# A change to a kernel

A Trainium2 kernel in raw Bass for eight cores. Each change is traced through the code before it is run; then its result is given, and at the end why.

## The reference

~~~python
import jax, jax.numpy as jnp
from jax import lax
import numpy as np
D_MODEL = 1024
BATCH = 16
SEQ = 2048
DEPTH = 2
N_MIXERS = 2
N_HGRN_LAYERS = (DEPTH + N_MIXERS - 1) // N_MIXERS
N_CONV_LAYERS = DEPTH // N_MIXERS
MEM_LEN = 256
HGRN_HEADS = 8
HGRN_DIM = D_MODEL // HGRN_HEADS
HGRN_CHUNK = 64
CONV_WIDTH = 31
XATTN_HEADS = 4
XATTN_DIM = D_MODEL // XATTN_HEADS
D_FF = 2816
RMS_EPS = 1e-6
LN_EPS = 1e-5
kernel_name = "hgrn2_conformer_conv_interleaved_macaron_memxattn"
def rms_norm(x, g):
    xf = x.astype(jnp.float32)
    y = xf * lax.rsqrt(jnp.mean(xf * xf, axis=-1, keepdims=True) + RMS_EPS)
    return (y * g.astype(jnp.float32)).astype(x.dtype)
def layer_norm(x, g, b):
    xf = x.astype(jnp.float32)
    mu = jnp.mean(xf, axis=-1, keepdims=True)
    var = jnp.mean(jnp.square(xf - mu), axis=-1, keepdims=True)
    y = (xf - mu) * lax.rsqrt(var + LN_EPS)
    return (y * g.astype(jnp.float32) + b.astype(jnp.float32)).astype(x.dtype)
def swiglu_ffn(h, w_in, w_out):
    gate, up = jnp.split(h @ w_in, 2, axis=-1)
    return (jax.nn.silu(gate) * up) @ w_out
def hgrn2_mixer(h, w_in, head_norm, w_out, lb):
    B, S, D = h.shape
    n_chunks = S // HGRN_CHUNK
    f32 = jnp.float32
    q, f, i, g = jnp.split(h @ w_in, 4, axis=-1)
    q = jax.nn.silu(q.astype(f32))
    ff = f.astype(f32)
    lbf = lb.astype(f32)
    log_forget = jnp.log(lbf + (1.0 - lbf) * jax.nn.sigmoid(ff))
    k = (1.0 - lbf) * jax.nn.sigmoid(-ff)
    v = i.astype(f32)
    def to_chunks(t):
        return t.reshape(B, n_chunks, HGRN_CHUNK, HGRN_HEADS, HGRN_DIM).transpose(1, 0, 3, 2, 4)
    causal = jnp.tril(jnp.ones((HGRN_CHUNK, HGRN_CHUNK), dtype=bool))
    def chunk_step(state, inp):
        qb, kb, vb, gb = inp
        G = jnp.cumsum(gb, axis=2)
        o_inter = jnp.einsum('bhtk,bhkv->bhtv', qb * jnp.exp(G), state)
        diff = G[:, :, :, None, :] - G[:, :, None, :, :]
        decay = jnp.exp(jnp.where(causal[None, None, :, :, None], diff, -jnp.inf))
        scores = jnp.einsum('bhtk,bhsk,bhtsk->bhts', qb, kb, decay)
        o_intra = jnp.einsum('bhts,bhsv->bhtv', scores, vb)
        G_last = G[:, :, -1:, :]
        k_dec = kb * jnp.exp(G_last - G)
        new_state = state * jnp.exp(G_last[:, :, 0, :, None]) + jnp.einsum('bhsk,bhsv->bhkv', k_dec, vb)
        return new_state, o_inter + o_intra
    state0 = jnp.zeros((B, HGRN_HEADS, HGRN_DIM, HGRN_DIM), f32)
    _, o = lax.scan(chunk_step, state0, (to_chunks(q), to_chunks(k), to_chunks(v), to_chunks(log_forget)))
    o = o.transpose(1, 0, 3, 2, 4).reshape(B, S, HGRN_HEADS, HGRN_DIM).astype(h.dtype)
    o = rms_norm(o, head_norm.reshape(HGRN_HEADS, HGRN_DIM)).reshape(B, S, D)
    o = o * jax.nn.silu(g)
    return o @ w_out
def conformer_conv_mixer(h, w_in, b_in, dw, dw_b, ln_g, ln_b, w_out, b_out):
    D = h.shape[-1]
    a, gate = jnp.split(h @ w_in + b_in, 2, axis=-1)
    u = a * jax.nn.sigmoid(gate)
    u = lax.conv_general_dilated(
        u, dw.astype(u.dtype)[:, None, :], window_strides=(1,),
        padding=[(CONV_WIDTH - 1, 0)],
        dimension_numbers=('NWC', 'WIO', 'NWC'), feature_group_count=D) + dw_b
    u = jax.nn.silu(layer_norm(u, ln_g, ln_b))
    return u @ w_out + b_out
def memory_cross_attention(h, mem_n, wq, wkv, wo):
    B, S, D = h.shape
    q = (h @ wq).reshape(B, S, XATTN_HEADS, XATTN_DIM)
    k, v = jnp.split(mem_n @ wkv, 2, axis=-1)
    k = k.reshape(B, MEM_LEN, XATTN_HEADS, XATTN_DIM)
    v = v.reshape(B, MEM_LEN, XATTN_HEADS, XATTN_DIM)
    s = jnp.einsum('bshd,bmhd->bhsm', q, k).astype(jnp.float32) * (XATTN_DIM ** -0.5)
    p = jax.nn.softmax(s, axis=-1).astype(v.dtype)
    o = jnp.einsum('bhsm,bmhd->bshd', p, v).reshape(B, S, D)
    return o @ wo
def setup_inputs(seed: int = 0) -> dict:
    key = jax.random.key(seed)
    ks = iter(jax.random.split(key, 40))
    D, F, L = D_MODEL, D_FF, DEPTH
    nA, nB = N_HGRN_LAYERS, N_CONV_LAYERS
    def w(shape, fan_in):
        return jax.random.normal(next(ks), shape, jnp.float32) * (fan_in ** -0.5)
    def gain(shape):
        return 1.0 + 0.02 * jax.random.normal(next(ks), shape, jnp.float32)
    def bias(shape):
        return 0.02 * jax.random.normal(next(ks), shape, jnp.float32)
    return {
        "x": jax.random.normal(next(ks), (BATCH, SEQ, D), jnp.float32),
        "mem": jax.random.normal(next(ks), (BATCH, MEM_LEN, D), jnp.float32),
        "ffn1_norm": gain((L, D)),
        "ffn1_w_in": w((L, D, 2 * F), D),
        "ffn1_w_out": w((L, F, D), F),
        "mix_norm": gain((L, D)),
        "hgrn_w_in": w((nA, D, 4 * D), D),
        "hgrn_head_norm": gain((nA, D)),
        "hgrn_w_out": w((nA, D, D), D),
        "hgrn_lb_logits": 0.1 * jax.random.normal(next(ks), (nA + 1, D), jnp.float32),
        "conv_w_in": w((nB, D, 2 * D), D),
        "conv_b_in": bias((nB, 2 * D)),
        "conv_dw": w((nB, CONV_WIDTH, D), CONV_WIDTH),
        "conv_dw_b": bias((nB, D)),
        "conv_ln_g": gain((nB, D)),
        "conv_ln_b": bias((nB, D)),
        "conv_w_out": w((nB, D, D), D),
        "conv_b_out": bias((nB, D)),
        "xattn_norm": gain((L, D)),
        "xattn_wq": w((L, D, D), D),
        "xattn_wkv": w((L, D, 2 * D), D),
        "xattn_wo": w((L, D, D), D),
        "ffn2_norm": gain((L, D)),
        "ffn2_w_in": w((L, D, 2 * F), D),
        "ffn2_w_out": w((L, F, D), F),
        "mem_norm": gain((D,)),
        "final_norm": gain((D,)),
    }
def reference(x, mem, ffn1_norm, ffn1_w_in, ffn1_w_out, mix_norm,
              hgrn_w_in, hgrn_head_norm, hgrn_w_out, hgrn_lb_logits,
              conv_w_in, conv_b_in, conv_dw, conv_dw_b, conv_ln_g, conv_ln_b, conv_w_out, conv_b_out,
              xattn_norm, xattn_wq, xattn_wkv, xattn_wo,
              ffn2_norm, ffn2_w_in, ffn2_w_out, mem_norm, final_norm):
    mem_n = rms_norm(mem, mem_norm)
    lower_bounds = jnp.cumsum(jax.nn.softmax(hgrn_lb_logits.astype(jnp.float32), axis=0), axis=0)
    h = x
    for layer in range(DEPTH):
        h = h + 0.5 * swiglu_ffn(rms_norm(h, ffn1_norm[layer]), ffn1_w_in[layer], ffn1_w_out[layer])
        hn = rms_norm(h, mix_norm[layer])
        j = layer // N_MIXERS
        if layer % N_MIXERS == 0:
            mixed = hgrn2_mixer(hn, hgrn_w_in[j], hgrn_head_norm[j], hgrn_w_out[j], lower_bounds[j])
        else:
            mixed = conformer_conv_mixer(hn, conv_w_in[j], conv_b_in[j], conv_dw[j], conv_dw_b[j],
                                         conv_ln_g[j], conv_ln_b[j], conv_w_out[j], conv_b_out[j])
        h = h + mixed.astype(h.dtype)
        h = h + memory_cross_attention(rms_norm(h, xattn_norm[layer]), mem_n,
                                       xattn_wq[layer], xattn_wkv[layer], xattn_wo[layer])
        h = h + 0.5 * swiglu_ffn(rms_norm(h, ffn2_norm[layer]), ffn2_w_in[layer], ffn2_w_out[layer])
    return rms_norm(h, final_norm)
~~~

## The kernel

This version passes the check below. Parts that the changes do not touch are left out, as marked.

~~~python
import math
import numpy as np
import concourse.bass as bass
import concourse.mybir as mybir
from concourse.bass_utils import run_bass_kernel_spmd
F32 = mybir.dt.float32
BF16 = mybir.dt.bfloat16
AF = mybir.ActivationFunctionType
ALU = mybir.AluOpType
D = 1024
KC = 8
FF = 2816
FC = 22
MEM = 256
CW = 31
PAD = 32
N_CORES = 8
RMS_EPS = 1e-6
LN_EPS = 1e-5
PG = 256
SPAN = 200
KEEP = 2
ENGS = ("pe", "act", "dve", "pool", "sp")
TABLES = {AF.Silu: 1, AF.Sigmoid: 2, AF.Tanh: 1, AF.Exp: 3, AF.Ln: 3, AF.Sqrt: 4}
def cols(ap):
    n = 1
    for s in ap.shape[1:]:
        n *= s
    return n
def narrow(*aps):
    return all(a.dtype == BF16 for a in aps)
def onchip(*aps):
    return not any("PSUM" in str(a.space).upper() for a in aps)
class Meter:
    def __init__(self):
        self.busy = 0.0
        self.late = 0.0
        self.table = 0
    def _set(self, busy, late, table=0):
        self.busy, self.late, self.table = busy, late, table
    def matmul(self, out, lhsT, rhs, start, stop):
        k = 4.0 if rhs.dtype == F32 else 1.0
        self._set(max(60.0, k * cols(rhs) * 0.4167 + 4), 230.0)
    def transpose(self, out, in_, identity):
        k = 4.0 if in_.dtype == F32 else 1.0
        self._set(max(60.0, k * in_.shape[0] * 0.4167 + 8), 230.0)
    def activation(self, out, in_, func, bias=0.0, scale=1.0, accum_out=None):
        p = sum(0.0 if type(a) in (int, float) else 93.0 for a in (bias, scale))
        q = 0.0 if accum_out is None else 190.0
        self._set(90 + p + q + 0.833 * cols(in_), 180.0, TABLES.get(func, 0))
    def _dve(self, n, rate, fixed=160.0):
        self._set(fixed + n * rate, 90.0)
    def tensor_tensor(self, out, in0, in1, op):
        self._dve(cols(out), 0.52 if narrow(out, in0, in1) else 1.04)
    def scalar_tensor_tensor(self, out, in0, scalar, in1, op0, op1):
        self._dve(cols(out), 1.04, 120.0 if cols(out) <= 128 else 160.0)
    def tensor_scalar(self, out, in0, scalar1, scalar2, op0, op1=None):
        two = 0.5 if onchip(out, in0) else 1.0
        self._dve(cols(out), 1.04 * two * (0.5 if narrow(out, in0) else 1.0))
    def tensor_copy(self, out, in_):
        two = 0.5 if onchip(out, in_) else 1.0
        self._dve(cols(out), 1.04 * two * (0.5 if narrow(out, in_) else 1.0))
    def reciprocal(self, out, in_):
        self._dve(cols(out), 6.25)
    def tensor_tensor_scan(self, out, data0, data1, initial, op0, op1):
        self._dve(cols(out), 2.12)
    def tensor_reduce(self, out, in_, op, axis):
        self._dve(cols(in_), 1.04)
    def memset(self, ap, value):
        self._dve(cols(ap), 0.52)
    def affine_select(self, out, in_, pattern, compare_op, fill, base, channel_multiplier):
        self._dve(cols(out), 1.04)
    def dma_start(self, out, in_, allow_slow_non_contiguous=False):
        n = out.shape[0] * cols(out)
        self._set(60.0, 2000.0 + n * 4 / 230.0)
class Heap:
    def __init__(self):
        self.a = []
    def push(self, x):
        a = self.a
        a.append(x)
        i = len(a) - 1
        while i:
            j = (i - 1) >> 1
            if a[j] <= x:
                break
            a[i] = a[j]
            i = j
        a[i] = x
# ... lines 90 to 108 left out
class Prog:
    def __init__(self):
        self.ops = []
        self.last_w = {}
        self.readers = {}
        self.groups = []
        self.place = []
        self.meter = Meter()
    def bank(self, pin=False):
        self.groups.append([])
        self.place.append(0)
        return len(self.groups) - 1
    def unpin(self, b):
        pass
    def op(self, eng, fn, reads=(), writes=(), dma=False):
        idx = len(self.ops)
        deps = set()
        for k in reads:
            w = self.last_w.get(k)
            if w is not None:
                deps.add(w)
        for k in writes:
            w = self.last_w.get(k)
            if w is not None:
                deps.add(w)
            deps.update(self.readers.get(k, ()))
        for k in reads:
            self.readers.setdefault(k, []).append(idx)
        opens = -1
        for k in writes:
            self.last_w[k] = idx
            self.readers[k] = []
        for k in set(reads) | set(writes):
            if k[0] == "ps":
                if not self.groups[k[1]]:
                    opens = k[1]
                self.groups[k[1]].append(idx)
        deps.discard(idx)
        m = self.meter
        fn(m)
        busy, late = m.busy, m.late
        if dma and eng == "pool":
            busy = 900.0
        elif eng == "pool":
            busy *= 2.0
        self.ops.append(dict(eng=eng, fn=fn, deps=deps, dma=dma, signal=False, busy=busy, late=late, table=m.table, opens=opens))
        return idx
# ... lines 156 to 159 left out
        after = [[] for _ in range(n)]
# ... lines 161 to 173 left out
        at = [0.0] * n
# ... lines 175 to 264 left out
    def emit(self, sems, dma_sems):
# ... lines 266 to 275 left out
        half = len(dma_sems) // 2
# ... lines 277 to 290 left out
        def semobj(s):
            return dma_sems[s[1]] if s[0] == "dma" else sems[s[1]]
        def run(eng_name, eng):
            waited = {}
            for o in per_eng[eng_name]:
# ... lines 296 to 307 left out
                for s, v in sorted(need.items()):
                    if waited.get(s, 0) >= v:
                        continue
                    eng.wait_ge(semobj(s), v)
                    waited[s] = v
                ins = o["fn"](eng)
# ... lines 314 to 317 left out
            for o in per_eng[eng_name]:
                if o["dma"]:
                    s = o["sem"]
                    if waited.get(s, 0) < o["val"]:
                        eng.wait_ge(semobj(s), o["val"])
                        waited[s] = o["val"]
        return run
class ABuf:
    def __init__(self, arena, off_bytes, n, dtype):
        esz = 4 if dtype == F32 else 2
        assert off_bytes % 4 == 0
        nb = n * esz
        assert nb % 4 == 0
        self.off = off_bytes
        self.esz = esz
        self.n = n
        a = arena[:, off_bytes // 4:(off_bytes + nb) // 4]
        self.ap = a if dtype == F32 else a.bitcast(BF16)
        assert tuple(self.ap.shape) == (128, n), (self.ap.shape, n)
    def keys(self, lo=0, hi=None):
        hi = self.n if hi is None else hi
        b0 = self.off + lo * self.esz
        b1 = self.off + hi * self.esz
        return [("pg", i) for i in range(b0 // PG, (b1 - 1) // PG + 1)]
class Carver:
    def __init__(self, arena, nbytes):
        self.arena = arena
        self.nbytes = nbytes
        self.off = 0
    base = 0
    def reset(self):
        self.off = self.base
    def take(self, n, dtype):
        esz = 4 if dtype == F32 else 2
        nb = (n * esz + PG - 1) // PG * PG
        assert self.off + nb <= self.nbytes, ("arena overflow", self.off, nb, self.nbytes)
        b = ABuf(self.arena, self.off, n, dtype)
        self.off += nb
        return b
def build(T=2048, NSEQ=2, stages=None, dump=None):
    NT = T // 128
    NB = T // 512
    ALL = ["ffn1_0", "mix_0", "xattn_0", "ffn2_0", "ffn1_1", "mix_1", "xattn_1", "ffn2_1", "final"]
    stages = ALL if stages is None else stages
    nc = bass.Bass("TRN2", target_bir_lowering=False)
    def din(name, shape):
        return nc.dram_tensor(name, list(shape), F32, kind="ExternalInput").ap()
# ... lines 365 to 388 left out
    y_d = nc.dram_tensor("y", [NSEQ, T, D], F32, kind="ExternalOutput").ap()
    dbg_d = nc.dram_tensor("dbg", [128, 8, 512], F32, kind="ExternalOutput").ap() if dump is not None else None
    HNT_B = KC * T * 2
    ARENA_B = HNT_B + 87 * 1024
    from contextlib import ExitStack
    es = ExitStack()
    with es:
        def sb(name, shape, dt):
            return es.enter_context(nc.sbuf_tensor(name, list(shape), dt))
        h = sb("h", [128, NT, D], F32)
        arena = sb("arena", [128, ARENA_B // 4], F32)
        gB = sb("gB", [128, 2, D], F32)
        hn_tok = sb("hn_tok", [128, 2, D], BF16)
# ... lines 402 to 413 left out
        ps = es.enter_context(nc.psum_tensor("ps", [128, 8, 512], F32))
        sems = {e: es.enter_context(nc.semaphore("s_" + e)) for e in ENGS}
        dma_sems = [es.enter_context(nc.semaphore("dq%d" % i)) for i in range(24)]
        block = es.enter_context(nc.Block())
        P = Prog()
        CV = Carver(arena, ARENA_B)
        CV.base = HNT_B
        hnT_buf = ABuf(arena, 0, KC * T, BF16)
        hnT = hnT_buf.ap.rearrange("p (c t) -> p c t", t=T)
        memt_buf = ABuf(arena, ARENA_B - 8192, 2 * D, F32)
        memt = memt_buf.ap.rearrange("p (t d) -> p t d", d=D)
        dwtok_buf = ABuf(arena, ARENA_B - 8192 - 4096, D, F32)
        dwtok = dwtok_buf.ap[0:CW, :]
        V_LB, V_OML, V_NOML, V_HN, V_BA, V_BG, V_DWB, V_LNG, V_LNB, V_L0, V_L1, V_BT, V_NH, V_LC = range(14)
        def psk(b):
            return [("ps", b)]
        def psb(b):
            return ps[:, P.place[b], :]
        def psb16(b):
            return ps[:, P.place[b], :].bitcast(BF16)
        def load_x_tile(sq, tt, eng="sp"):
            P.op(eng, lambda e: e.dma_start(out=h[:, tt, :], in_=x_d[sq, tt * 128:(tt + 1) * 128, :]), writes=[("h", tt)], dma=True)
        for tt in range(4):
            load_x_tile(0, tt)
# ... lines 438 to 446 left out
        def load_vec(slot, src):
            P.op("sp", lambda e: e.dma_start(out=vecs[:, slot, :], in_=src.rearrange("(c p) -> p c", p=128), allow_slow_non_contiguous=True), writes=[("vec", slot)], dma=True)
        def load_vectors():
# ... lines 450 to 457 left out
            P.op("dve", lambda e: e.tensor_tensor(out=vecs[:, V_LB, :], in0=vecs[:, V_L0, :], in1=vecs[:, V_L1, :], op=ALU.subtract), reads=[("vec", V_L0), ("vec", V_L1)], writes=[("vec", V_LB)])
            P.op("act", lambda e: e.activation(out=vecs[:, V_LB, :], in_=vecs[:, V_LB, :], func=AF.Sigmoid), reads=[("vec", V_LB)], writes=[("vec", V_LB)])
            P.op("dve", lambda e: e.tensor_scalar(out=vecs[:, V_OML, :], in0=vecs[:, V_LB, :], scalar1=-1.0, scalar2=1.0, op0=ALU.mult, op1=ALU.add), reads=[("vec", V_LB)], writes=[("vec", V_OML)])
            P.op("dve", lambda e: e.tensor_scalar(out=vecs[:, V_NH, :], in0=vecs[:, V_OML, :], scalar1=-0.5, scalar2=None, op0=ALU.mult), reads=[("vec", V_OML)], writes=[("vec", V_NH)])
            P.op("dve", lambda e: e.tensor_tensor(out=vecs[:, V_BT, :], in0=vecs[:, V_LB, :], in1=vecs[:, V_NH, :], op=ALU.subtract), reads=[("vec", V_LB), ("vec", V_NH)], writes=[("vec", V_BT)])
            P.op("act", lambda e: e.activation(out=vecs[:, V_LC, :], in_=vecs[:, V_OML, :], func=AF.Ln, scale=0.5), reads=[("vec", V_OML)], writes=[("vec", V_LC)])
            P.op("sp", lambda e: e.dma_start(out=dwtok[:], in_=cv_dw_d[0]), writes=dwtok_buf.keys(), dma=True)
            b0 = P.bank()
# ... lines 466 to 468 left out
        def load_gain(slot, src):
            P.op("sp", lambda e: e.dma_start(out=gB[:, slot, :], in_=src.partition_broadcast(128)), writes=[("gB", slot)], dma=True)
        gslot = [0]
        def norm_stats(src_tile_ap, col, rkeys):
            P.op("act", lambda e: e.activation(out=junk[:], in_=src_tile_ap, func=AF.Square, accum_out=stat[:, 0, col:col + 1]), reads=rkeys, writes=[("ss", col), "junk"])
        def norm_rstd(n):
            P.op("act", lambda e: e.activation(out=stat[:, 1, 0:n], in_=stat[:, 0, 0:n], func=AF.Sqrt, bias=RMS_EPS, scale=1.0 / D), reads=[("ss", c) for c in range(n)], writes=["sd"])
            P.op("dve", lambda e: e.reciprocal(out=stat[:, 2, 0:n], in_=stat[:, 1, 0:n]), reads=["sd"], writes=["rstd"])
        def begin_norm(gain_src):
            g = gslot[0] % 2
            gslot[0] += 1
            load_gain(g, gain_src)
            return g
        def block_rstd(blk):
            c0 = blk * 4
            for tt in range(c0, c0 + 4):
                norm_stats(h[:, tt, :], tt, [("h", tt)])
            P.op("act", lambda e: e.activation(out=stat[:, 1, c0:c0 + 4], in_=stat[:, 0, c0:c0 + 4], func=AF.Sqrt, bias=RMS_EPS, scale=1.0 / D), reads=[("ss", c) for c in range(c0, c0 + 4)], writes=[("sd", blk)])
            P.op("dve", lambda e: e.reciprocal(out=stat[:, 2, c0:c0 + 4], in_=stat[:, 1, c0:c0 + 4]), reads=[("sd", blk)], writes=[("rstd", blk)])
        def norm_block(blk, g, skip_rstd=False):
            if not skip_rstd:
                block_rstd(blk)
            for tt in range(blk * 4, blk * 4 + 4):
                s = tt % 2
                P.op("dve", lambda e, tt=tt, s=s: e.scalar_tensor_tensor(out=hn_tok[:, s, :], in0=h[:, tt, :], scalar=stat[:, 2, tt:tt + 1], in1=gB[:, g, :], op0=ALU.mult, op1=ALU.mult),
                     reads=[("h", tt), ("rstd", blk), ("gB", g)], writes=[("hn_tok", s)])
                b = P.bank()
                for c in range(KC):
                    P.op("pe", lambda e, c=c, s=s, b=b: e.transpose(out=psb16(b)[:, c * 128:(c + 1) * 128], in_=hn_tok[:, s, c * 128:(c + 1) * 128], identity=ident[:]),
                         reads=[("hn_tok", s), "ident"], writes=psk(b))
                eng = "act" if tt % 2 == 0 else "dve"
                if eng == "act":
                    fn = lambda e, tt=tt, b=b: e.activation(out=hnT[:, :, tt * 128:(tt + 1) * 128], in_=psb16(b).rearrange("p (c t) -> p c t", t=128), func=AF.Copy)
                else:
                    fn = lambda e, tt=tt, b=b: e.tensor_copy(out=hnT[:, :, tt * 128:(tt + 1) * 128], in_=psb16(b).rearrange("p (c t) -> p c t", t=128))
                P.op(eng, fn, reads=psk(b), writes=[k for c in range(KC) for k in hnT_buf.keys(c * T + tt * 128, c * T + (tt + 1) * 128)])
        fin_stage = [ABuf(arena, ARENA_B - 16384 + i * 4096, D, F32) for i in range(4)]
        fin_i = [0]
        def final_block(blk, g, sq_i):
            for tt in range(blk * 4, blk * 4 + 4):
                fs = fin_stage[fin_i[0] % 4]
                fin_i[0] += 1
                norm_stats(h[:, tt, :], tt, [("h", tt)])
                P.op("act", lambda e, tt=tt: e.activation(out=stat[:, 1, tt:tt + 1], in_=stat[:, 0, tt:tt + 1], func=AF.Sqrt, bias=RMS_EPS, scale=1.0 / D), reads=[("ss", tt)], writes=[("sdt", tt), ("sd", blk)])
                P.op("dve", lambda e, tt=tt: e.reciprocal(out=stat[:, 2, tt:tt + 1], in_=stat[:, 1, tt:tt + 1]), reads=[("sdt", tt), ("sd", blk)], writes=[("rt", tt), ("rstd", blk)])
                P.op("dve", lambda e, tt=tt, fs=fs: e.scalar_tensor_tensor(out=fs.ap, in0=h[:, tt, :], scalar=stat[:, 2, tt:tt + 1], in1=gB[:, g, :], op0=ALU.mult, op1=ALU.mult),
                     reads=[("h", tt), ("rt", tt), ("rstd", blk), ("gB", g)], writes=fs.keys())
                P.op("sp", lambda e, tt=tt, fs=fs: e.dma_start(out=y_d[sq_i, tt * 128:(tt + 1) * 128, :], in_=fs.ap), reads=fs.keys(), writes=[("y", sq_i, tt)], dma=True)
                if sq_i + 1 < NSEQ:
                    load_x_tile(sq_i + 1, tt)
        def hnT_keys(blk):
            if blk not in hk_cache:
                hk_cache[blk] = [k for c in range(KC) for k in hnT_buf.keys(c * T + blk * 512, c * T + (blk + 1) * 512)]
            return hk_cache[blk]
        hk_cache = {}
        def wload(dst_ap, src_ap, wkeys):
            P.op("pool", lambda e: e.dma_start(out=dst_ap, in_=src_ap), writes=wkeys, dma=True)
        def add_to_h(tt, half, b):
            P.op("dve", lambda e: e.tensor_tensor(out=h[:, tt, half * 512:(half + 1) * 512], in0=psb(b), in1=h[:, tt, half * 512:(half + 1) * 512], op=ALU.add),
                 reads=psk(b) + [("h", tt)], writes=[("h", tt)])
        def emit_ffn(which, layer, hook, middle=None, lead=None):
            win = ffn_win_d[which][layer]
            wout = ffn_wout_d[which][layer]
            CV.reset()
            NS = 3
            wi = [CV.take(KC * 512, BF16) for _ in range(NS)]
            wo = [CV.take(2 * D, BF16) for _ in range(NS)]
            sg = [CV.take(512, BF16) for _ in range(2)]
            act = [CV.take(2 * 512, BF16) for _ in range(3)]
            NG = FC // 2
            def load_group(g):
                s = g % NS
                wiv = wi[s].ap.rearrange("p (a k n) -> p a k n", a=2, n=256)
                f0 = g * 256
                wload(wiv[:, 0], win[:, f0:f0 + 256].rearrange("(k p) n -> p k n", p=128), wi[s].keys(0, KC * 256))
                wload(wiv[:, 1], win[:, FF + f0:FF + f0 + 256].rearrange("(k p) n -> p k n", p=128), wi[s].keys(KC * 256, 2 * KC * 256))
                wload(wo[s].ap.rearrange("p (j n) -> p j n", n=D), wout[f0:f0 + 256, :].rearrange("(j p) n -> p j n", p=128), wo[s].keys())
            load_group(0)
            if lead is not None:
                lead()
            load_group(1)
            ai = [0]
            pending = [None]
            def gateup(g, blk, a):
                s = g % NS
                wiv = wi[s].ap.rearrange("p (a k n) -> p a k n", a=2, n=256)
                actv = act[a].ap.rearrange("p (j n) -> p j n", n=512)
                for j in range(2):
                    bg = P.bank()
                    bu = P.bank()
                    for (bb, ga) in ((bg, 0), (bu, 1)):
                        for k in range(KC):
                            P.op("pe", lambda e, bb=bb, ga=ga, k=k, j=j: e.matmul(psb(bb), lhsT=wiv[:, ga, k, j * 128:(j + 1) * 128], rhs=hnT[:, k, blk * 512:(blk + 1) * 512], start=(k == 0), stop=(k == KC - 1)),
                                 reads=wi[s].keys(ga * KC * 256, (ga + 1) * KC * 256) + hnT_keys(blk), writes=psk(bb))
                    P.op("act", lambda e, bg=bg, j=j: e.activation(out=sg[j].ap, in_=psb(bg), func=AF.Silu), reads=psk(bg), writes=sg[j].keys())
                    P.op("dve", lambda e, bu=bu, j=j: e.tensor_tensor(out=actv[:, j, :], in0=psb(bu), in1=sg[j].ap, op=ALU.mult),
                         reads=psk(bu) + sg[j].keys(), writes=act[a].keys(j * 512, (j + 1) * 512))
            def outproj(g, blk, a):
                s = g % NS
                wov = wo[s].ap.rearrange("p (j n) -> p j n", n=D)
                actv = act[a].ap.rearrange("p (j n) -> p j n", n=512)
                for t4 in range(4):
                    tt = blk * 4 + t4
                    for half in range(2):
                        bo = P.bank()
                        for j in range(2):
                            P.op("pe", lambda e, bo=bo, j=j, t4=t4, half=half: e.matmul(psb(bo), lhsT=actv[:, j, t4 * 128:(t4 + 1) * 128], rhs=wov[:, j, half * 512:(half + 1) * 512], start=(j == 0), stop=(j == 1)),
                                 reads=act[a].keys() + wo[s].keys(), writes=psk(bo))
                        P.op("dve", lambda e, bo=bo, tt=tt, half=half: e.scalar_tensor_tensor(out=h[:, tt, half * 512:(half + 1) * 512], in0=psb(bo), scalar=0.5, in1=h[:, tt, half * 512:(half + 1) * 512], op0=ALU.mult, op1=ALU.add),
                             reads=psk(bo) + [("h", tt)], writes=[("h", tt)])
            TAIL = 2
            units = [(g, blk) for g in range(NG - TAIL) for blk in range(NB)]
            units += [(g, blk) for blk in range(NB) for g in range(NG - TAIL, NG)]
            for i, (g, blk) in enumerate(units):
                a = ai[0] % 3
                ai[0] += 1
                gateup(g, blk, a)
                if pending[0] is not None:
                    outproj(*pending[0])
                    if pending[0][0] == NG - 1:
                        hook(pending[0][1])
                pending[0] = (g, blk, a)
                if blk == 0 and g + 2 < NG and g < NG - TAIL:
                    load_group(g + 2)
                if middle is not None and i == 5 * NB:
                    middle()
            outproj(*pending[0])
            hook(pending[0][1])
        def emit_xattn(layer, hook):
            wq_d = xa_wq_d[layer]
            wkv_d = xa_wkv_d[layer]
            wo_d = xa_wo_d[layer]
            CV.reset()
            wq = CV.take(KC * D, BF16)
            wo = CV.take(KC * D, BF16)
            wkv = [CV.take(KC * 512, BF16) for _ in range(2)]
            kT = CV.take(KC * MEM, BF16)
            vsb = CV.take(2 * D, BF16)
            qT = CV.take(KC * 512, BF16)
            oT = CV.take(KC * 512, BF16)
            expT = [CV.take(2 * 512, BF16) for _ in range(2)]
            rB = [CV.take(512, F32) for _ in range(2)]
            wqv = wq.ap.rearrange("p (f k n) -> p f k n", f=2, n=512)
            wov = wo.ap.rearrange("p (f k n) -> p f k n", f=2, n=512)
            kTv = kT.ap.rearrange("p (c m) -> p c m", m=MEM)
            vv = vsb.ap.rearrange("p (t n) -> p t n", n=D)
            qTv = qT.ap.rearrange("p (c n) -> p c n", n=512)
            oTv = oT.ap.rearrange("p (c n) -> p c n", n=512)
            def load_kvblk(i):
                wload(wkv[i % 2].ap.rearrange("p (k n) -> p k n", n=512), wkv_d[:, i * 512:(i + 1) * 512].rearrange("(k p) n -> p k n", p=128), wkv[i % 2].keys())
            load_kvblk(0)
            load_kvblk(1)
            for hf in range(2):
                wload(wqv[:, hf], wq_d[:, hf * 512:(hf + 1) * 512].rearrange("(k p) n -> p k n", p=128), wq.keys(hf * KC * 512, (hf + 1) * KC * 512))
            for i in range(4):
                wv = wkv[i % 2].ap.rearrange("p (k n) -> p k n", n=512)
                if i < 2:
                    for c4 in range(4):
                        b = P.bank()
                        for k in range(KC):
                            P.op("pe", lambda e, b=b, k=k, c4=c4, wv=wv: e.matmul(ps[:, P.place[b], 0:MEM], lhsT=wv[:, k, c4 * 128:(c4 + 1) * 128], rhs=memnT[:, k, :], start=(k == 0), stop=(k == KC - 1)),
                                 reads=wkv[i % 2].keys() + ["memnT"], writes=psk(b))
                        P.op("act", lambda e, b=b, c=i * 4 + c4: e.activation(out=kTv[:, c, :], in_=ps[:, P.place[b], 0:MEM], func=AF.Copy, scale=float(256 ** -0.5)), reads=psk(b), writes=kT.keys())
                else:
                    for mt in range(2):
# ... lines 634 to 640 left out
            for hf in range(2):
                wload(wov[:, hf], wo_d[:, hf * 512:(hf + 1) * 512].rearrange("(k p) n -> p k n", p=128), wo.keys(hf * KC * 512, (hf + 1) * KC * 512))
            xi = [0]
            def qproj(blk):
                for c in range(KC):
                    b = P.bank()
                    for k in range(KC):
                        P.op("pe", lambda e, b=b, k=k, c=c: e.matmul(psb(b), lhsT=wqv[:, c // 4, k, (c % 4) * 128:(c % 4 + 1) * 128], rhs=hnT[:, k, blk * 512:(blk + 1) * 512], start=(k == 0), stop=(k == KC - 1)),
                             reads=wq.keys() + hnT_keys(blk), writes=psk(b))
                    if c % 2 == 0:
                        P.op("act", lambda e, b=b, c=c: e.activation(out=qTv[:, c, :], in_=psb(b), func=AF.Copy), reads=psk(b), writes=qT.keys(c * 512, (c + 1) * 512))
                    else:
                        P.op("dve", lambda e, b=b, c=c: e.tensor_copy(out=qTv[:, c, :], in_=psb(b)), reads=psk(b), writes=qT.keys(c * 512, (c + 1) * 512))
            def woproj(blk):
                for t4 in range(4):
                    tt = blk * 4 + t4
                    for half in range(2):
                        b = P.bank()
                        for c in range(KC):
                            P.op("pe", lambda e, b=b, c=c, t4=t4, half=half: e.matmul(psb(b), lhsT=oTv[:, c, t4 * 128:(t4 + 1) * 128], rhs=wov[:, half, c, :], start=(c == 0), stop=(c == KC - 1)),
                                 reads=oT.keys() + wo.keys(), writes=psk(b))
                        add_to_h(tt, half, b)
            pend_hook = [None]
            qproj(0)
            for blk in range(NB):
                def scores(hh, xs):
                    ev = expT[xs].ap.rearrange("p (t n) -> p t n", n=512)
                    for mt in range(2):
                        b = P.bank()
                        for j in range(2):
                            c = 2 * hh + j
                            P.op("pe", lambda e, b=b, j=j, c=c, mt=mt: e.matmul(psb(b), lhsT=kTv[:, c, mt * 128:(mt + 1) * 128], rhs=qTv[:, c, :], start=(j == 0), stop=(j == 1)),
                                 reads=kT.keys() + qT.keys(c * 512, (c + 1) * 512), writes=psk(b))
                        P.op("act", lambda e, b=b, mt=mt, ev=ev: e.activation(out=ev[:, mt, :], in_=psb(b), func=AF.Exp), reads=psk(b), writes=expT[xs].keys(mt * 512, (mt + 1) * 512))
                def attend(hh, xs):
                    ev = expT[xs].ap.rearrange("p (t n) -> p t n", n=512)
# ... lines 677 to 681 left out
                    for j in range(2):
                        c = 2 * hh + j
                        b = P.bank()
                        for mt in range(2):
                            P.op("pe", lambda e, b=b, c=c, mt=mt, ev=ev: e.matmul(psb(b), lhsT=vv[:, mt, c * 128:(c + 1) * 128], rhs=ev[:, mt, :], start=(mt == 0), stop=(mt == 1)),
                                 reads=vsb.keys() + expT[xs].keys(), writes=psk(b))
                        P.op("dve", lambda e, b=b, c=c, xs=xs: e.tensor_tensor(out=oTv[:, c, :], in0=psb(b), in1=rB[xs].ap, op=ALU.mult), reads=psk(b) + rB[xs].keys(), writes=oT.keys(c * 512, (c + 1) * 512))
                scores(0, 0)
                for hh in range(4):
                    if hh + 1 < 4:
                        scores(hh + 1, (hh + 1) % 2)
                    attend(hh, hh % 2)
                if blk + 1 < NB:
                    qproj(blk + 1)
                if pend_hook[0] is not None:
                    hook(pend_hook[0])
                    pend_hook[0] = None
                woproj(blk)
                if hasattr(hook, "pre"):
                    hook.pre(blk)
                pend_hook[0] = blk
            hook(pend_hook[0])
        def emit_conv(hook):
            CV.reset()
            TP = T + PAD
# ... lines 707 to 716 left out
            CH = Carver(arena, HNT_B) if HNT_B >= 31 * 1024 else CV
# ... lines 718 to 730 left out
            def bout_add(tt):
                P.op("pool", lambda e: e.tensor_tensor(out=h[:, tt, :], in0=h[:, tt, :], in1=gB[:, g, :], op=ALU.add), reads=[("h", tt), ("gB", g)], writes=[("h", tt)])
            def load_wi(c):
                s = c % 3
                v = wi[s].ap.rearrange("p (a k n) -> p a k n", a=2, n=128)
                wload(v[:, 0], cv_win_d[0][:, c * 128:(c + 1) * 128].rearrange("(k p) n -> p k n", p=128), wi[s].keys(0, KC * 128))
                wload(v[:, 1], cv_win_d[0][:, D + c * 128:D + (c + 1) * 128].rearrange("(k p) n -> p k n", p=128), wi[s].keys(KC * 128, 2 * KC * 128))
# ... lines 738 to 762 left out
            def conv_outproj(blk):
                for t4 in range(4):
                    tt = blk * 4 + t4
                    for half in range(2):
                        b = P.bank()
                        for c in range(KC):
                            P.op("pe", lambda e, b=b, c=c, t4=t4, half=half: e.matmul(psb(b), lhsT=yTv[:, c, t4 * 128:(t4 + 1) * 128], rhs=woutv[:, half, c, :], start=(c == 0), stop=(c == KC - 1)),
                                 reads=yT.keys() + wout.keys(), writes=psk(b))
                        add_to_h(tt, half, b)
            pend_out = [None]
            def build_dg(c):
                d = di[0] % 2
                di[0] += 1
                dgv = dg[d].ap.rearrange("p (j n) -> p j n", n=128)
                NP_ = 21
                P.op("pool", lambda e: e.tensor_tensor(out=dgv[:, 0:NP_, :], in0=identf[:, None, :].to_broadcast([128, NP_, 128]), in1=dwT[:, c, 0:NP_, None].to_broadcast([128, NP_, 128]), op=ALU.mult),
                     reads=["identf", "dwT"], writes=dg[d].keys(0, NP_ * 128))
                P.op("dve", lambda e: e.tensor_tensor(out=dgv[:, NP_:CW, :], in0=identf[:, None, :].to_broadcast([128, CW - NP_, 128]), in1=dwT[:, c, NP_:CW, None].to_broadcast([128, CW - NP_, 128]), op=ALU.mult),
                     reads=["identf", "dwT"], writes=dg[d].keys(NP_ * 128, CW * 128))
                return d, dgv
            next_dg = [build_dg(0)]
            def normalize_chunk(c):
                n = c % 2
                P.op("dve", lambda e: e.tensor_tensor(out=nrm[n].ap, in0=u2v[:, c, :], in1=meanB.ap, op=ALU.subtract), reads=u2.keys(c * 512, (c + 1) * 512) + meanB.keys(), writes=nrm[n].keys())
                P.op("dve", lambda e: e.tensor_tensor(out=nrm[n].ap, in0=nrm[n].ap, in1=rstdB.ap, op=ALU.mult), reads=nrm[n].keys() + rstdB.keys(), writes=nrm[n].keys())
                P.op("dve", lambda e: e.tensor_scalar(out=nrm[n].ap, in0=nrm[n].ap, scalar1=vecs[:, V_LNG, c:c + 1], scalar2=vecs[:, V_LNB, c:c + 1], op0=ALU.mult, op1=ALU.add),
                     reads=nrm[n].keys() + [("vec", V_LNG), ("vec", V_LNB)], writes=nrm[n].keys())
                P.op("act", lambda e: e.activation(out=yTv[:, c, :], in_=nrm[n].ap, func=AF.Silu), reads=nrm[n].keys(), writes=yT.keys(c * 512, (c + 1) * 512))
# ... lines 791 to 812 left out
                    def stats_mm(bs=bs, bq=bq, c=c, d=d):
                        P.op("pe", lambda e: e.matmul(psb(bs), lhsT=ones[:], rhs=u2b[d].ap, start=(c == 0), stop=(c == KC - 1)), reads=u2b[d].keys() + ["ones"], writes=psk(bs))
                        P.op("pe", lambda e: e.matmul(psb(bq), lhsT=ones[:], rhs=sq[d].ap, start=(c == 0), stop=(c == KC - 1)), reads=sq[d].keys() + ["ones"], writes=psk(bq))
# ... lines 816 to 837 left out
        def emit_hgrn(hook):
            CV.reset()
            GH = 4
            NWO = 5
# ... lines 842 to 844 left out
            SQ = [CV.take(512, F32) for _ in range(2)]
            A = [CV.take(512, F32) for _ in range(2)]
# ... lines 847 to 854 left out
            U = [CV.take(512, F32) for _ in range(2)]
# ... lines 856 to 858 left out
            def load_head(hd):
                s = hd % 2
                v = wi[s].ap.rearrange("p (a k n) -> p a k n", a=4, n=128)
                for a in (1, 0, 3, 2):
                    wload(v[:, a], hg_win_d[0][:, a * D + hd * 128:a * D + (hd + 1) * 128].rearrange("(k p) n -> p k n", p=128), wi[s].keys(a * KC * 128, (a + 1) * KC * 128))
            def load_out(hd):
                wload(wo[hd % NWO].ap, hg_wout_d[0][hd * 128:(hd + 1) * 128, :], wo[hd % NWO].keys())
            def quad(buf):
                return buf.ap.rearrange("p (t n) -> p t n", n=128)
# ... lines 868 to 872 left out
                def grp(a):
                    bb = P.bank()
                    for k in range(KC):
                        P.op("pe", lambda e, k=k: e.matmul(psb(bb), lhsT=v[:, a, k, :], rhs=hnT[:, k, blk * 512:(blk + 1) * 512], start=(k == 0), stop=(k == KC - 1)),
                             reads=wi[s].keys(a * KC * 128, (a + 1) * KC * 128) + hnT_keys(blk), writes=psk(bb))
                    return bb
# ... lines 879 to 972 left out
            def step(gen):
                if gen is not None:
                    next(gen, None)
            def drain(gen):
                if gen is not None:
                    for _ in gen:
                        pass
# ... lines 980 to 998 left out
        for sq_i in range(NSEQ):
            def middle(sq_i=sq_i):
                if sq_i == 0:
                    load_vectors()
                if any(st.startswith("xattn") for st in stages):
                    g = gslot[0] % 2
                    gslot[0] += 1
                    load_gain(g, mem_norm_d)
                    P.op("sp", lambda e, sq_i=sq_i: e.dma_start(out=memt[:], in_=mem_d[sq_i].rearrange("(t p) d -> p t d", p=128)), writes=memt_buf.keys(), dma=True)
                    for mt in range(2):
                        norm_stats(memt[:, mt, :], 16 + mt, memt_buf.keys())
                    P.op("act", lambda e: e.activation(out=stat[:, 1, 16:18], in_=stat[:, 0, 16:18], func=AF.Sqrt, bias=RMS_EPS, scale=1.0 / D), reads=[("ss", 16), ("ss", 17)], writes=[("sd", "m")])
                    P.op("dve", lambda e: e.reciprocal(out=stat[:, 2, 16:18], in_=stat[:, 1, 16:18]), reads=[("sd", "m")], writes=[("rstd", "m")])
                    for mt in range(2):
                        s = mt % 2
                        P.op("dve", lambda e, mt=mt, s=s, g=g: e.scalar_tensor_tensor(out=hn_tok[:, s, :], in0=memt[:, mt, :], scalar=stat[:, 2, 16 + mt:17 + mt], in1=gB[:, g, :], op0=ALU.mult, op1=ALU.mult),
                             reads=memt_buf.keys() + [("rstd", "m"), ("gB", g)], writes=[("hn_tok", s)])
                        b = P.bank()
                        for c in range(KC):
                            P.op("pe", lambda e, c=c, s=s, b=b: e.transpose(out=psb16(b)[:, c * 128:(c + 1) * 128], in_=hn_tok[:, s, c * 128:(c + 1) * 128], identity=ident[:]),
                                 reads=[("hn_tok", s), "ident"], writes=psk(b))
                        P.op("dve", lambda e, mt=mt, b=b: e.tensor_copy(out=memnT[:, :, mt * 128:(mt + 1) * 128], in_=psb16(b).rearrange("p (c t) -> p c t", t=128)), reads=psk(b), writes=["memnT"])
# ... lines 1021 to 1031 left out
            def store_block(blk, sq_i=sq_i):
                for tt in range(blk * 4, blk * 4 + 4):
                    P.op("sp", lambda e, tt=tt: e.dma_start(out=y_d[sq_i, tt * 128:(tt + 1) * 128, :], in_=h[:, tt, :]), reads=[("h", tt)], writes=[("y", sq_i, tt)], dma=True)
            def tail_hook_factory(sq_i=sq_i):
                if has_final:
                    gf = begin_norm(fin_norm_d)
                    inner = lambda blk: final_block(blk, gf, sq_i)
                else:
                    inner = store_block
                def tail(blk):
                    inner(blk)
                return tail
# ... lines 1044 to 1049 left out
                def lead(g0=g0):
                    for blk in range(1, NB):
                        for tt in range(blk * 4, blk * 4 + 4):
                            load_x_tile(0, tt, "pool")
                        norm_block(blk, g0)
# ... lines 1055 to 1062 left out
                        def hk(blk, gn=gn, pre_done=pre_done):
                            norm_block(blk, gn, skip_rstd=(blk in pre_done))
                        def hk_pre(blk, pre_done=pre_done):
                            block_rstd(blk)
                            pre_done.add(blk)
# ... lines 1068 to 1073 left out
        def _(e):
            run("sp", e)
        @block.scalar
        def _(e):
            run("act", e)
        @block.vector
        def _(e):
            run("dve", e)
        @block.gpsimd
        def _(e):
            run("pool", e)
        @block.tensor
        def _(e):
            run("pe", e)
    return nc
_IN_NAMES = ["x", "mem", "ffn1_norm", "ffn1_w_in", "ffn1_w_out", "mix_norm", "hgrn_w_in", "hgrn_head_norm",
# ... lines 1090 to 1092 left out
def kernel(**inputs):
    arrs = {k: np.ascontiguousarray(np.asarray(inputs[k], dtype=np.float32)) for k in _IN_NAMES}
    B, T, _ = arrs["x"].shape
# ... lines 1096 to 1106 left out
~~~

## The check

Each version is built for the chip and then run in the instruction-level simulator with its race detector on. The run must end, and the outputs must be finite and agree with the reference within bounds. A version can fail by a data race, a semaphore race, a deadlock, NaN or inf, wrong values, a read of memory that it has not written, or a refusal by the build. The simulator fills memory that was never written with NaN and refuses most reads of bytes that still belong to an earlier tile.

## Change 1, to the kernel above

~~~diff
--- before.py
+++ after.py
@@ -496,17 +496,12 @@
                 for c in range(KC):
                     P.op("pe", lambda e, c=c, s=s, b=b: e.transpose(out=psb16(b)[:, c * 128:(c + 1) * 128], in_=hn_tok[:, s, c * 128:(c + 1) * 128], identity=ident[:]),
                          reads=[("hn_tok", s), "ident"], writes=psk(b))
-                eng = "act" if tt % 2 == 0 else "dve"
-                if eng == "act":
-                    fn = lambda e, tt=tt, b=b: e.activation(out=hnT[:, :, tt * 128:(tt + 1) * 128], in_=psb16(b).rearrange("p (c t) -> p c t", t=128), func=AF.Copy)
-                else:
-                    fn = lambda e, tt=tt, b=b: e.tensor_copy(out=hnT[:, :, tt * 128:(tt + 1) * 128], in_=psb16(b).rearrange("p (c t) -> p c t", t=128))
-                P.op(eng, fn, reads=psk(b), writes=[k for c in range(KC) for k in hnT_buf.keys(c * T + tt * 128, c * T + (tt + 1) * 128)])
-        fin_stage = [ABuf(arena, ARENA_B - 16384 + i * 4096, D, F32) for i in range(4)]
+                P.op("act", lambda e, tt=tt, b=b: e.activation(out=hnT[:, :, tt * 128:(tt + 1) * 128], in_=psb16(b).rearrange("p (c t) -> p c t", t=128), func=AF.Copy), reads=psk(b), writes=[k for c in range(KC) for k in hnT_buf.keys(c * T + tt * 128, c * T + (tt + 1) * 128)])
+        fin_stage = [ABuf(arena, ARENA_B - 8192 + i * 4096, D, F32) for i in range(2)]
         fin_i = [0]
         def final_block(blk, g, sq_i):
             for tt in range(blk * 4, blk * 4 + 4):
-                fs = fin_stage[fin_i[0] % 4]
+                fs = fin_stage[fin_i[0] % 2]
                 fin_i[0] += 1
                 norm_stats(h[:, tt, :], tt, [("h", tt)])
                 P.op("act", lambda e, tt=tt: e.activation(out=stat[:, 1, tt:tt + 1], in_=stat[:, 0, tt:tt + 1], func=AF.Sqrt, bias=RMS_EPS, scale=1.0 / D), reads=[("ss", tt)], writes=[("sdt", tt), ("sd", blk)])
@@ -530,30 +525,37 @@
             win = ffn_win_d[which][layer]
             wout = ffn_wout_d[which][layer]
             CV.reset()
-            NS = 3
-            wi = [CV.take(KC * 512, BF16) for _ in range(NS)]
-            wo = [CV.take(2 * D, BF16) for _ in range(NS)]
+            NW, NO, NA = 3, 4, 3
+            wi = [CV.take(KC * 512, BF16) for _ in range(NW)]
+            wo = [CV.take(2 * D, BF16) for _ in range(NO)]
             sg = [CV.take(512, BF16) for _ in range(2)]
-            act = [CV.take(2 * 512, BF16) for _ in range(3)]
+            act = [CV.take(4 * 512, BF16) for _ in range(NA)]
             NG = FC // 2
-            def load_group(g):
-                s = g % NS
+            def load_wi(g):
+                s = g % NW
                 wiv = wi[s].ap.rearrange("p (a k n) -> p a k n", a=2, n=256)
                 f0 = g * 256
                 wload(wiv[:, 0], win[:, f0:f0 + 256].rearrange("(k p) n -> p k n", p=128), wi[s].keys(0, KC * 256))
                 wload(wiv[:, 1], win[:, FF + f0:FF + f0 + 256].rearrange("(k p) n -> p k n", p=128), wi[s].keys(KC * 256, 2 * KC * 256))
+            def load_wo(g):
+                s = g % NO
+                f0 = g * 256
                 wload(wo[s].ap.rearrange("p (j n) -> p j n", n=D), wout[f0:f0 + 256, :].rearrange("(j p) n -> p j n", p=128), wo[s].keys())
-            load_group(0)
+            packs = [(0,)] + [(g, g + 1) for g in range(1, NG, 2)]
+            load_wi(0)
             if lead is not None:
                 lead()
-            load_group(1)
-            ai = [0]
-            pending = [None]
-            def gateup(g, blk, a):
-                s = g % NS
+            load_wo(0)
+            load_wi(1)
+            load_wi(2)
+            load_wo(1)
+            load_wo(2)
+            def gateup(g, i, blk, a):
+                s = g % NW
                 wiv = wi[s].ap.rearrange("p (a k n) -> p a k n", a=2, n=256)
                 actv = act[a].ap.rearrange("p (j n) -> p j n", n=512)
                 for j in range(2):
+                    q = i * 2 + j
                     bg = P.bank()
                     bu = P.bank()
                     for (bb, ga) in ((bg, 0), (bu, 1)):
@@ -561,39 +563,41 @@
                             P.op("pe", lambda e, bb=bb, ga=ga, k=k, j=j: e.matmul(psb(bb), lhsT=wiv[:, ga, k, j * 128:(j + 1) * 128], rhs=hnT[:, k, blk * 512:(blk + 1) * 512], start=(k == 0), stop=(k == KC - 1)),
                                  reads=wi[s].keys(ga * KC * 256, (ga + 1) * KC * 256) + hnT_keys(blk), writes=psk(bb))
                     P.op("act", lambda e, bg=bg, j=j: e.activation(out=sg[j].ap, in_=psb(bg), func=AF.Silu), reads=psk(bg), writes=sg[j].keys())
-                    P.op("dve", lambda e, bu=bu, j=j: e.tensor_tensor(out=actv[:, j, :], in0=psb(bu), in1=sg[j].ap, op=ALU.mult),
-                         reads=psk(bu) + sg[j].keys(), writes=act[a].keys(j * 512, (j + 1) * 512))
-            def outproj(g, blk, a):
-                s = g % NS
-                wov = wo[s].ap.rearrange("p (j n) -> p j n", n=D)
+                    P.op("dve", lambda e, bu=bu, j=j, q=q: e.tensor_tensor(out=actv[:, q, :], in0=psb(bu), in1=sg[j].ap, op=ALU.mult),
+                         reads=psk(bu) + sg[j].keys(), writes=act[a].keys(q * 512, (q + 1) * 512))
+            def outproj(pack, blk, a):
                 actv = act[a].ap.rearrange("p (j n) -> p j n", n=512)
+                wov = [wo[g % NO].ap.rearrange("p (j n) -> p j n", n=D) for g in pack]
+                nq = 2 * len(pack)
                 for t4 in range(4):
                     tt = blk * 4 + t4
                     for half in range(2):
                         bo = P.bank()
-                        for j in range(2):
-                            P.op("pe", lambda e, bo=bo, j=j, t4=t4, half=half: e.matmul(psb(bo), lhsT=actv[:, j, t4 * 128:(t4 + 1) * 128], rhs=wov[:, j, half * 512:(half + 1) * 512], start=(j == 0), stop=(j == 1)),
-                                 reads=act[a].keys() + wo[s].keys(), writes=psk(bo))
+                        for q in range(nq):
+                            P.op("pe", lambda e, bo=bo, q=q, t4=t4, half=half: e.matmul(psb(bo), lhsT=actv[:, q, t4 * 128:(t4 + 1) * 128], rhs=wov[q // 2][:, q % 2, half * 512:(half + 1) * 512], start=(q == 0), stop=(q == nq - 1)),
+                                 reads=act[a].keys(q * 512, (q + 1) * 512) + wo[pack[q // 2] % NO].keys(q % 2 * D, (q % 2 + 1) * D), writes=psk(bo))
                         P.op("dve", lambda e, bo=bo, tt=tt, half=half: e.scalar_tensor_tensor(out=h[:, tt, half * 512:(half + 1) * 512], in0=psb(bo), scalar=0.5, in1=h[:, tt, half * 512:(half + 1) * 512], op0=ALU.mult, op1=ALU.add),
                              reads=psk(bo) + [("h", tt)], writes=[("h", tt)])
-            TAIL = 2
-            units = [(g, blk) for g in range(NG - TAIL) for blk in range(NB)]
-            units += [(g, blk) for blk in range(NB) for g in range(NG - TAIL, NG)]
-            for i, (g, blk) in enumerate(units):
-                a = ai[0] % 3
-                ai[0] += 1
-                gateup(g, blk, a)
-                if pending[0] is not None:
-                    outproj(*pending[0])
-                    if pending[0][0] == NG - 1:
-                        hook(pending[0][1])
-                pending[0] = (g, blk, a)
-                if blk == 0 and g + 2 < NG and g < NG - TAIL:
-                    load_group(g + 2)
-                if middle is not None and i == 5 * NB:
+            pending = None
+            for i, (pack, blk) in enumerate((pack, blk) for pack in packs for blk in range(NB)):
+                a = i % NA
+                for j, g in enumerate(pack):
+                    gateup(g, j, blk, a)
+                    if blk == NB - 1 and NW <= g + NW < NG:
+                        load_wi(g + NW)
+                if pending is not None:
+                    outproj(*pending)
+                    if pending[0] is packs[-1]:
+                        hook(pending[1])
+                if blk == 0 and pack is not packs[0]:
+                    for g in pack:
+                        if g + 2 < NG:
+                            load_wo(g + 2)
+                pending = (pack, blk, a)
+                if middle is not None and i == 2 * NB:
                     middle()
-            outproj(*pending[0])
-            hook(pending[0][1])
+            outproj(*pending)
+            hook(pending[1])
         def emit_xattn(layer, hook):
             wq_d = xa_wq_d[layer]
             wkv_d = xa_wkv_d[layer]
~~~

### Trace

1. Hunks in order.
- `norm_block`: every copy from the transpose bank to `hnT` becomes an ACT `activation` Copy; half were DVE `tensor_copy`.
- `fin_stage`: four 4096-byte buffers from `ARENA_B - 16384` become two from `ARENA_B - 8192`, indexed `% 2`.
- `emit_ffn` buffers: `wi` 3, `wo` 4, `act` 3 of double length. `load_group` splits into `load_wi` and `load_wo`.
- `gateup` gains `i` and `q = i * 2 + j`.
- `outproj` takes a pack and accumulates 2 or 4 matmuls per bank.
- The driver walks `packs` by block, with new load points, new hook test, and `middle()` at `i == 2 * NB`.

2. The evacuation. Is the operand legal for ACT? The input is `psb16(b)`, bf16 in PSUM, and the output is bf16 SBUF. ScalarE may read PSUM at any dtype aligned to its element size, as the Trainium skill's page on PSUM states; the 4-byte restriction concerns writes. The shape is [128, 8, 128] on both sides. `tt=tt, b=b` are bound as defaults. The op has `reads=psk(b)` and all eight column ranges of `hnT` as writes, so it follows the eighth transpose and precedes `gateup` reads through `hnT_keys`. The removed names `eng` and `fn` have no later use in `norm_block`.

3. Space. With T=2048, `HNT_B` = 8*2048*2 = 32768 and `ARENA_B` = 32768+89088 = 121856. FFN takes 3*8192 = 24576 for `wi`, 4*4096 = 16384 for `wo`, 2*1024 = 2048 for `sg`, and 3*4096 = 12288 for `act`. The sum is 55296, ending at byte 88064. `dwtok` begins at 109568 and `memt` at 113664. Neither is touched by FFN buffers, so moving `middle` has no alias with the weights.

4. `fin_stage`. Slot 0 covers 113664 to 117760 and slot 1 covers 117760 to 121856, pages 444 to 459 and 460 to 475. Both lie over `memt`. Could the second sequence's memory load overwrite a tile whose store is in flight? The store has `reads=fs.keys()`; the memory DMA has `writes=memt_buf.keys()` over pages 444 to 475. The WAR edge comes from `deps.update(self.readers.get(k, ()))`. Reuse within `final_block`: tile 2 writes slot 0 with `writes=fs.keys()` and so depends on tile 0's store. Fewer slots only lengthen waiting. The index stays in 0..1 for a list of two.

5. Group cover. `FC`=22 gives `NG`=11. `range(1, 11, 2)` is 1,3,5,7,9, so packs are (0), (1,2), (3,4), (5,6), (7,8), (9,10). Each group occurs once, and no pack reaches group 11. With NB=4 there are 24 units.

6. `wi` trips. Initially groups 0,1,2 go to slots 0,1,2. At unit 3, after `gateup(0, 0, 3, ...)`, `load_wi(3)` goes to slot 0, whose final reader has just been recorded. At pack (1,2), block 3: `gateup(1)`, load 4 into slot 1, `gateup(2)`, load 5 into slot 2. For pack (3,4), block 3: after 3 comes load 6 into slot 0, after 4 load 7 into slot 1. Pack (5,6) loads 8 and 9; pack (7,8) loads 10 after group 7, while 11 is refused by `g + NW < NG`. Is a load recorded before the last use of the old group anywhere? No: it always follows the `gateup` on the last block, and its page keys give the edge to the matmuls. Groups 0 to 10 are all resident before their first read.

7. `wo` trips. Initial loads are 0,1,2. At unit 4, pack (1,2) block 0, the pending outproj is ((0,), 3) and is recorded first; then `load_wo(3)` takes slot 3 and `load_wo(4)` slot 0. Group 0's last reader is that outproj. At unit 8, outproj((1,2), 3) comes first, then loads 5 and 6 into slots 1 and 2. At unit 12, loads 7 and 8 take slots 3 and 0 after outproj((3,4), 3). At unit 16, loads 9 and 10 take slots 1 and 2. At unit 20, 11 and 12 are refused. Does outproj((9,10), 0) at unit 21 see both? Group 9 in slot 1 and 10 in slot 2 were recorded at unit 16, and no later write touches them.

8. Activation slots. Unit i writes slot i%3; the reader is recorded in unit i+1, and the slot is next written at i+3. Pack 0 writes q=0,1 and outproj has `nq` = 2, so the never-written upper half is not read. A two-group pack writes q=0..3: `i`=0 gives 0,1 and `i`=1 gives 2,3. Each range is 1024 bytes, whole pages. The matmul reads `act[a].keys(q * 512, ...)`, matching the slice `actv[:, q, ...]`.

9. Weight rows. `wov[q // 2][:, q % 2, ...]` maps q=3 to the second group, second 128 rows, matching `gateup(pack[1])`, j=1. `q % 2 * D` parses as (q%2)*D, so the key range is 2048 bytes at 0 or 2048, the exact half read. The source row range is f0 to f0+256, rearranged `(j p)`, so row j*128+p agrees with the gate column block j.

10. PSUM accumulation. `start=(q == 0)` and `stop=(q == nq - 1)` bracket one group in a fresh logical bank. Every matmul writes `psk(bo)`, so they chain in q order, and the DVE add depends on the last. Output is 512 fp32, one bank. Bank assignment and reordering are partly left out; the printed grouping adds every op touching `("ps", b)` to its group, including the two extra matmuls.

11. Closures. The functions run once on `Meter` and later on the engine. `bo,q,t4,half` are defaults; `wov`, `actv`, `nq` and `blk` are locals of one `outproj` call and never rebound. In `gateup`, `q=q` is bound and `a`, `wiv`, `actv` are call locals. No stale value results.

12. Hook. `pending[0] is packs[-1]` compares the same tuple object taken from the list. Units 21, 22, 23 fire it for blocks 0,1,2, and the statements after the loop fire block 3. When block 0's hook overwrites `hnT` block 0, all eleven gateups of that block and its last outproj have been recorded. The same placement makes `h` final before norm or store; `load_x_tile` follows the final store with a write of `("h", tt)`.

13. `middle` now runs at unit 8. `lead` has already emitted its norms. The hook runs only in the last pack, so order among gain-slot users before it is unchanged. `memnT` writes carry their key against earlier attention reads. `hn_tok` slots are keyed.

14. Synchronisation. `emit` and the ordering pass are partly left out, so their exact waits are not judged. Each new dependency points to an earlier `idx`, so the printed graph has no cycle. Pool DMAs keep their shapes and separate destination keys.

15. Weighing. No certain or possible fault emerged. The riskiest access is `load_wo(4)` into slot 0 while group 0's last block may still be in matmul; it closes through the preceding `outproj(*pending)` and the `deps.update(self.readers.get(k, ()))` edge. Arithmetic sums the same terms, with more of them in fp32 PSUM. The forecast is that the check is met.

Verdict before the run: it passes the check (chance of passing: 93 in 100).

### Result

The version passed the check. It also gave the right result on a Trainium2 chip.

## Why change 1 passed

A near version gave wrong values:

~~~text
output 0 (16, 2048, 1024): relative error 1.635e-01 (under 2e-2 is asked for); farthest at (2, 271, 484): -1.9168567657470703 for -0.952383816242218
~~~

From that version to this one:

~~~diff
--- before.py
+++ after.py
@@ -542,17 +542,19 @@
                 f0 = g * 256
                 wload(wo[s].ap.rearrange("p (j n) -> p j n", n=D), wout[f0:f0 + 256, :].rearrange("(j p) n -> p j n", p=128), wo[s].keys())
+            packs = [(0,)] + [(g, g + 1) for g in range(1, NG, 2)]
             load_wi(0)
             if lead is not None:
                 lead()
+            load_wo(0)
             load_wi(1)
-            load_wo(0)
+            load_wi(2)
             load_wo(1)
-            load_wi(2)
-            def gateup(g, blk, a):
+            load_wo(2)
+            def gateup(g, i, blk, a):
                 s = g % NW
                 wiv = wi[s].ap.rearrange("p (a k n) -> p a k n", a=2, n=256)
                 actv = act[a].ap.rearrange("p (j n) -> p j n", n=512)
                 for j in range(2):
-                    q = g % 2 * 2 + j
+                    q = i * 2 + j
                     bg = P.bank()
                     bu = P.bank()
@@ -564,34 +566,33 @@
                     P.op("dve", lambda e, bu=bu, j=j, q=q: e.tensor_tensor(out=actv[:, q, :], in0=psb(bu), in1=sg[j].ap, op=ALU.mult),
                          reads=psk(bu) + sg[j].keys(), writes=act[a].keys(q * 512, (q + 1) * 512))
-            def outproj(pr, blk, a):
+            def outproj(pack, blk, a):
                 actv = act[a].ap.rearrange("p (j n) -> p j n", n=512)
-                wov = [wo[(2 * pr + i) % NO].ap.rearrange("p (j n) -> p j n", n=D) for i in range(2)]
+                wov = [wo[g % NO].ap.rearrange("p (j n) -> p j n", n=D) for g in pack]
+                nq = 2 * len(pack)
                 for t4 in range(4):
                     tt = blk * 4 + t4
                     for half in range(2):
                         bo = P.bank()
-                        for q in range(4):
-                            P.op("pe", lambda e, bo=bo, q=q, t4=t4, half=half: e.matmul(psb(bo), lhsT=actv[:, q, t4 * 128:(t4 + 1) * 128], rhs=wov[q // 2][:, q % 2, half * 512:(half + 1) * 512], start=(q == 0), stop=(q == 3)),
-                                 reads=act[a].keys(q * 512, (q + 1) * 512) + wo[(2 * pr + q // 2) % NO].keys(q % 2 * D, (q % 2 + 1) * D), writes=psk(bo))
+                        for q in range(nq):
+                            P.op("pe", lambda e, bo=bo, q=q, t4=t4, half=half: e.matmul(psb(bo), lhsT=actv[:, q, t4 * 128:(t4 + 1) * 128], rhs=wov[q // 2][:, q % 2, half * 512:(half + 1) * 512], start=(q == 0), stop=(q == nq - 1)),
+                                 reads=act[a].keys(q * 512, (q + 1) * 512) + wo[pack[q // 2] % NO].keys(q % 2 * D, (q % 2 + 1) * D), writes=psk(bo))
                         P.op("dve", lambda e, bo=bo, tt=tt, half=half: e.scalar_tensor_tensor(out=h[:, tt, half * 512:(half + 1) * 512], in0=psb(bo), scalar=0.5, in1=h[:, tt, half * 512:(half + 1) * 512], op0=ALU.mult, op1=ALU.add),
                              reads=psk(bo) + [("h", tt)], writes=[("h", tt)])
-            NP = NG // 2
             pending = None
-            for i, (pr, blk) in enumerate((pr, blk) for pr in range(NP) for blk in range(NB)):
+            for i, (pack, blk) in enumerate((pack, blk) for pack in packs for blk in range(NB)):
                 a = i % NA
-                gateup(2 * pr, blk, a)
-                if blk == NB - 1 and 2 * pr + 3 < NG:
-                    load_wi(2 * pr + 3)
-                gateup(2 * pr + 1, blk, a)
-                if blk == NB - 1 and 2 * pr + 4 < NG:
-                    load_wi(2 * pr + 4)
+                for j, g in enumerate(pack):
+                    gateup(g, j, blk, a)
+                    if blk == NB - 1 and NW <= g + NW < NG:
+                        load_wi(g + NW)
                 if pending is not None:
                     outproj(*pending)
-                    if pending[0] == NP - 1:
+                    if pending[0] is packs[-1]:
                         hook(pending[1])
-                if blk == 0 and pr + 1 < NP:
-                    load_wo(2 * pr + 2)
-                    load_wo(2 * pr + 3)
-                pending = (pr, blk, a)
+                if blk == 0 and pack is not packs[0]:
+                    for g in pack:
+                        if g + 2 < NG:
+                            load_wo(g + 2)
+                pending = (pack, blk, a)
                 if middle is not None and i == 2 * NB:
                     middle()
~~~

`FC` = 22 gives `NG` = 11, an odd count, while the change joins the groups in twos so that one bank accumulates four matmuls. The easiest break was the leftover group. `packs = [(0,)] + [(g, g + 1) for g in range(1, NG, 2)]` puts the single group first, then (1, 2) to (9, 10), and `nq = 2 * len(pack)` keeps the single pack from reading `act` quarters that it did not write.

The near version had `NP = NG // 2`, which is 5. Its loop over `range(NP)` ran `gateup` and `outproj` for groups 0 to 9 only. It did load `wi` for group 10 (`load_wi(2 * pr + 4)` at `pr` = 3), but never `wo`, and no matmul used it. So 256 of the 2816 FFN columns were missing from every FFN call. Each bank still had a complete start-to-stop group and every value was finite, so the message is a plain mismatch: relative error 1.635e-01 against 2e-2. The message does not name the missing group; the lines do. The rule comes from the code and the reference: `outproj` must sum all of `D_FF`.

The moved loads hold too: `load_wo(g + 2)` comes after the pending `outproj`, so the overwritten slot's last reader is already recorded.

The trace in hindsight. Step 5 decided it by listing the packs and finding each of the 11 groups once; steps 8 and 9 closed the single pack and the mapping of `q` to weight rows. Recounting gives the same numbers: FFN buffers of 55296 bytes ending at 88064, 24 units, `load_wi(10)` after group 7 in pack (7, 8), `load_wo(9)` and `load_wo(10)` at unit 16, and hooks at units 21 to 23 and after the loop. Steps 10 and 14 rested partly on left-out ordering, bank placement and wait code. The simulator pass settles those doubts for the schedule the build made, and the separate chip run gave the right result.

To carry over. When a loop over groups is rewritten to take them in twos, count the groups with the real constants, check that an odd leftover is computed and summed as well as loaded, and check that a short pack reads only the slices it wrote.
